# A change to a kernel

A Trainium2 kernel in Tile for eight cores. Each change is traced through the code before it is run; then its result is given, and at the end why.

## The inputs

From the reference program:

~~~python
D_MODEL = 1024
BATCH = 1
SEQ = 256
DEPTH = 2
N_MIXERS = 2
N_GDN_LAYERS = (DEPTH + 1) // 2
N_SB_LAYERS = DEPTH // 2
GDN_HEAD_DIM = 128
GDN_QK_HEADS = D_MODEL // 128
GDN_V_HEADS = 2 * GDN_QK_HEADS
GDN_KEY_DIM = GDN_QK_HEADS * GDN_HEAD_DIM
GDN_VAL_DIM = GDN_V_HEADS * GDN_HEAD_DIM
GDN_CONV_K = 4
GDN_CONV_DIM = 2 * GDN_KEY_DIM + GDN_VAL_DIM
GDN_IN_DIM = GDN_CONV_DIM + GDN_VAL_DIM + 2 * GDN_V_HEADS
GDN_CHUNK = 64
SB_HEAD_DIM = 128
SB_HEADS = D_MODEL // SB_HEAD_DIM
SB_DIM = SB_HEADS * SB_HEAD_DIM
SB_BLOCK = 128
FF_DIM = 7 * D_MODEL // 2
N_EXPERTS = 8
TOP_K = 2
DEEPNORM_ALPHA = (2.0 * DEPTH) ** 0.25
DEEPNORM_BETA = (8.0 * DEPTH) ** -0.25
LN_EPS = 1e-5
RMS_EPS = 1e-6
kernel_name = 'hybrid_gdn_stickbreak_moe_deepnorm'
~~~

The reference program's inputs, by name, type and shape, before any split over the cores:

~~~text
x: bfloat16 [1, 256, 1024]
gdn_w_in: bfloat16 [1, 1024, 6176]
gdn_conv_w: bfloat16 [1, 4, 4096]
gdn_a_log: bfloat16 [1, 16]
gdn_dt_bias: bfloat16 [1, 16]
gdn_norm_w: bfloat16 [1, 128]
gdn_w_out: bfloat16 [1, 2048, 1024]
sb_w_in: bfloat16 [1, 1024, 3072]
sb_w_out: bfloat16 [1, 1024, 1024]
ffn_w_gate: bfloat16 [1, 1024, 3584]
ffn_w_up: bfloat16 [1, 1024, 3584]
ffn_w_down: bfloat16 [1, 3584, 1024]
moe_router: bfloat16 [1, 1024, 8]
moe_w_gate: bfloat16 [1, 8, 1024, 3584]
moe_w_up: bfloat16 [1, 8, 1024, 3584]
moe_w_down: bfloat16 [1, 8, 3584, 1024]
ln_g: bfloat16 [2, 2, 1024]
ln_b: bfloat16 [2, 2, 1024]
~~~

## The kernel

This version passes the check below.

~~~python
from contextlib import ExitStack
import ml_dtypes
import numpy as np
import concourse.bass as bass
import concourse.tile as tile
from concourse import mybir
ALL = ("core_a", "core_b", "hbm")
GROUPS = [list(range(8))]
BF = mybir.dt.bfloat16
F32 = mybir.dt.float32
I32 = mybir.dt.int32
ACT = mybir.ActivationFunctionType
OP = mybir.AluOpType
ALPHA = 4.0 ** 0.25
LN_EPS = 1e-5
RMS_EPS = 1e-6
CAP = 96
CAP2 = 80
FC = 112
SLOT = 24576
LNEXP, SILU = "natural_log_exp_and_others", "silu_and_others"
def input_shard_spec():
    return {
        "ffn_w_gate": (None, None, ALL),
        "ffn_w_up": (None, None, ALL),
        "ffn_w_down": (None, ALL, None),
        "gdn_w_out": (None, ALL, None),
        "sb_w_out": (None, ALL, None),
        "moe_w_gate": (None, ALL, None, None),
        "moe_w_up": (None, ALL, None, None),
        "moe_w_down": (None, ALL, None, None),
    }
def _constants():
    i = np.arange(128)
    r, c = i[:, None], i[None, :]
    cols = [
        (r == c),
        np.ones((128, 128)),
        (r <= c),
        np.ones((128, 128)),
        (r < c),
        -1.0 * (r >= c),
        -1e30 * (r >= c),
    ]
    for m in (1, 2, 4, 8, 16, 32, 64):
        cols.append(-(((c // m) % 2 == 1) & (r // m == c // m - 1)).astype(np.float64))
    return np.concatenate([np.asarray(x, np.float64) for x in cols], axis=1).astype(ml_dtypes.bfloat16)
def kernel(tc: tile.TileContext, ins: dict, outs: list) -> None:
    nc = tc.nc
    out = outs[0]
    V, S, G, T = nc.vector, nc.scalar, nc.gpsimd, nc.tensor
    pid_sp = nc.sync.partition_id()
    pid_act = nc.scalar.partition_id()
    pid_g = nc.gpsimd.partition_id()
    pid_v = nc.vector.partition_id()
    const_dram = nc.inline_tensor(_constants(), name="kconst")
    with ExitStack() as st, ExitStack() as ph:
        cp = st.enter_context(tc.sbuf_pool(name="cp", bufs=1))
        wp = st.enter_context(tc.sbuf_pool(name="wp", bufs=1))
        cm = st.enter_context(tc.sbuf_pool(name="cm", bufs=1))
        ap_ = ph.enter_context(tc.sbuf_pool(name="ph_g", bufs=1))
        def phase(name):
            ph.close()
            return ph.enter_context(tc.sbuf_pool(name=f"ph_{name}", bufs=1, reuse_waits="tile"))
        ps = st.enter_context(tc.psum_pool(name="ps", bufs=8))
        def bank(shape, dt=F32, name="bk"):
            return ps.tile(shape, dt, name=name, tag="bk")
        def wtile(slot, off, shape, name):
            return wp.tile(shape, BF, name=name, offset=slot * SLOT + off)
        def table(name):
            tc.keep_in_program_order(S.preload_act_table_set(name))
        consts = cp.tile([128, 14 * 128], BF, name="consts")
        nc.sync.dma_start(out=consts[:, 0:512], in_=const_dram[:, 0:512])
        ident, ones, uincl, _, ustrict, nlincl, negm = (consts[:, 128 * n:128 * n + 128] for n in range(7))
        xr = wtile(3, 0, [128, 2, 1024], "xr")
        for t in range(2):
            nc.sync.dma_start(out=xr[:, t], in_=ins["x"][0, t * 128:(t + 1) * 128, :])
        w_in = ins["gdn_w_in"][0].rearrange("(k p) f -> p k f", p=128)
        wk = wtile(4, 0, [128, 8, 128], "wk")
        wq = wtile(4, 2048, [128, 8, 128], "wq")
        wv = wtile(4, 4096, [128, 8, 256], "wv")
        wz = wtile(4, 8192, [128, 8, 256], "wz")
        wo = wtile(4, 12288, [128, 2, 1024], "wo")
        wab = cp.tile([128, 8, 4], BF, name="wab")
        rows = cp.tile([1, 4], BF, name="rows")
        cwa = cp.tile([8, 128], BF, name="cwa")
        cwb = cp.tile([9, 128], BF, name="cwb")
        cwd = ins["gdn_conv_w"][0]
        nc.sync.dma_start(out=wk[:], in_=w_in[:, :, bass.ds(pid_sp * 128 + 1024, 128)])
        S.dma_start(out=cwa[0:4], in_=cwd[:, bass.ds(pid_act * 128 + 1024, 128)])
        S.dma_start(out=rows[:, 0:2], in_=ins["gdn_a_log"][:, bass.ds(pid_act * 2, 2)])
        S.dma_start(out=rows[:, 2:4], in_=ins["gdn_dt_bias"][:, bass.ds(pid_act * 2, 2)])
        S.dma_start(out=cwa[4:8], in_=cwd[:, bass.ds(pid_act * 128, 128)])
        G.dma_start(out=cwb[0:4], in_=cwd[:, bass.ds(pid_g * 256 + 2048, 128)])
        G.dma_start(out=cwb[4:8], in_=cwd[:, bass.ds(pid_g * 256 + 2176, 128)])
        G.dma_start(out=cwb[8:9], in_=ins["gdn_norm_w"][:, :])
        nc.sync.dma_start(out=wab[:, :, 0:2], in_=w_in[:, :, bass.ds(pid_sp * 2 + 6144, 2)])
        nc.sync.dma_start(out=wab[:, :, 2:4], in_=w_in[:, :, bass.ds(pid_sp * 2 + 6160, 2)])
        nc.sync.dma_start(out=wq[:], in_=w_in[:, :, bass.ds(pid_sp * 128, 128)])
        nc.sync.dma_start(out=wv[:], in_=w_in[:, :, bass.ds(pid_sp * 256 + 2048, 256)])
        nc.sync.dma_start(out=consts[:, 512:], in_=const_dram[:, 512:])
        nc.sync.dma_start(out=wz[:], in_=w_in[:, :, bass.ds(pid_sp * 256 + 4096, 256)])
        lnr = cp.tile([64, 128], BF, name="lnr")
        nc.sync.dma_start(out=lnr[0:32], in_=ins["ln_g"].rearrange("i j (c p) -> (i j c) p", p=128))
        nc.sync.dma_start(out=lnr[32:64], in_=ins["ln_b"].rearrange("i j (c p) -> (i j c) p", p=128))
        nc.sync.dma_start(out=wo[:], in_=ins["gdn_w_out"][0].rearrange("(k p) d -> p k d", p=128))
        fg = wtile(5, 0, [128, 8, 448], "fg")
        fu = wtile(5, 7168, [128, 8, 448], "fu")
        fd = wtile(5, 14336, [FC, 4, 1024], "fd")
        nc.sync.dma_start(out=fg[:], in_=ins["ffn_w_gate"][0].rearrange("(k p) f -> p k f", p=128))
        nc.sync.dma_start(out=fu[:], in_=ins["ffn_w_up"][0].rearrange("(k p) f -> p k f", p=128))
        nc.sync.dma_start(out=fd[:], in_=ins["ffn_w_down"][0].rearrange("(m p) d -> p m d", p=FC))
        sw = ins["sb_w_in"][0].rearrange("(k p) f -> p k f", p=128)
        swq = wtile(4, 16384, [128, 8, 128], "swq")
        swk = wtile(4, 18432, [128, 8, 128], "swk")
        swv = wtile(4, 20480, [128, 8, 128], "swv")
        swo = wtile(4, 22528, [128, 1024], "swo")
        rt = cp.tile([128, 8, 8], BF, name="rt")
        def load_sb():
            nc.sync.dma_start(out=swk[:], in_=sw[:, :, bass.ds(pid_sp * 128 + 1024, 128)])
            nc.sync.dma_start(out=swq[:], in_=sw[:, :, bass.ds(pid_sp * 128, 128)])
            nc.sync.dma_start(out=swv[:], in_=sw[:, :, bass.ds(pid_sp * 128 + 2048, 128)])
            nc.sync.dma_start(out=swo[:], in_=ins["sb_w_out"][0])
            nc.sync.dma_start(out=rt[:], in_=ins["moe_router"][0].rearrange("(k p) e -> p k e", p=128))
        mwg = ins["moe_w_gate"][0, 0].rearrange("(k p) f -> p k f", p=128)
        mwu = ins["moe_w_up"][0, 0].rearrange("(k p) f -> p k f", p=128)
        mwd = ins["moe_w_down"][0, 0].rearrange("(m p) d -> p m d", p=128)
        order = [0, 1, 2, 3, 5, 4, 6]
        mw = {}
        def load_moe(i, gate=None, slot=None, tag=""):
            s = order[i] % 6 if slot is None else slot
            g = wtile(s, 0, [128, 8, 512], f"mg{tag}{i}")
            u = wtile(s, 8192, [128, 8, 512], f"mu{tag}{i}")
            d = wtile(s, 16384, [128, 4, 1024], f"md{tag}{i}")
            dm = [nc.sync.dma_start(out=g[:], in_=mwg[:, :, i * 512:(i + 1) * 512]),
                  nc.sync.dma_start(out=u[:], in_=mwu[:, :, i * 512:(i + 1) * 512]),
                  nc.sync.dma_start(out=d[:], in_=mwd[:, 4 * i:4 * i + 4])]
            if gate is not None:
                for x in dm:
                    tc.add_manual_dep(x.ins, gate.ins.name, mybir.DependencyInfo(
                        mybir.DependencyClass.Sync, mybir.DependencyReason.DATA), reason="pace")
            mw[i] = (g, u, d)
        epsr = cp.tile([128, 2], F32, name="epsr")
        V.memset(epsr[:, 0:1], RMS_EPS)
        V.memset(epsr[:, 1:2], LN_EPS)
        table(LNEXP)
        def rsqrt(dst, src, eps, scale=1.0):
            S.activation(dst, src, ACT.Ln, bias=epsr[:, eps:eps + 1], scale=scale)
            return S.activation(dst, dst, ACT.Exp, scale=-0.5)
        def silu(dst, src):
            return S.activation(dst, src, ACT.Silu)
        def warm(src, n):
            pw_ = bank([128, 512], F32, "warm")
            for _ in range(n):
                T.matmul(pw_[:, 0:src.shape[1]], src[:, 0:128], src, start=True, stop=True)
            return pw_
        wz0 = wtile(3, 21504, [128, 512], "wz0")
        V.memset(wz0[:], 0.0)
        warm(wz0[:], 8)
        xT = wtile(3, 4096, [128, 8, 256], "xT")
        for t in range(2):
            pt = bank([128, 8, 128], BF, "pt")
            for k in range(8):
                T.transpose(pt[:, k], xr[:, t, k * 128:(k + 1) * 128], ident)
            V.tensor_copy(xT[:, 0:4, t * 128:(t + 1) * 128], pt[:, 0:4])
            S.copy(xT[:, 4:8, t * 128:(t + 1) * 128], pt[:, 4:8])
        pad = ap_.tile([128, 4, 259], BF, name="pad")
        G.memset(pad[:, :, 0:3], 0.0)
        cv = ap_.tile([128, 2, 256], F32, name="cv")
        se = ap_.tile([128, 2, 256], F32, name="se")
        vT = ap_.tile([128, 2, 256], BF, name="vT")
        convs = ((wk, 0), (wq, 0), (wv, 0), (wv, 128))
        cwt = cp.tile([128, 17], F32, name="cwt")
        diag = wtile(3, 17408, [128, 16, 128], "diag")
        def proj(n):
            w, o = convs[n]
            pp = bank([128, 256], F32, "pp")
            for k in range(8):
                T.matmul(pp[:], w[:, k, o:o + 128], xT[:, k], start=(k == 0), stop=(k == 7))
            S.copy(pad[:, n, 3:259], pp[:])
        def conv(n):
            pc = bank([128, 256], F32, "pc")
            for j in range(4):
                T.matmul(pc[:], diag[:, 4 * n + j], pad[:, n, j:j + 256], start=(j == 0), stop=(j == 3))
            return pc
        def silu_le(dst, src, tmp):
            S.activation(tmp, src, ACT.Exp, scale=-1.0)
            V.tensor_scalar(tmp, tmp, 1e18, None, OP.min)
            S.activation(tmp, tmp, ACT.Ln, bias=1.0)
            S.activation(tmp, tmp, ACT.Exp, scale=-1.0)
            V.tensor_tensor(dst, tmp, src, OP.mult)
        sq = ap_.tile([128, 2, 256], BF, name="sq")
        kq = ap_.tile([128, 2, 256], BF, name="kq")
        rn = ap_.tile([128, 2, 256], F32, name="rn")
        def l2norm(n):
            V.tensor_tensor(sq[:, n], cv[:, n], cv[:, n], OP.mult)
            pss = bank([128, 256], F32, "pss")
            T.matmul(pss[:], ones, sq[:, n], start=True, stop=True)
            rsqrt(rn[:, n], pss[:], 0)
            V.scalar_tensor_tensor(kq[:, n], cv[:, n], 1.0 if n == 0 else 128.0 ** -0.5, rn[:, n], OP.mult, OP.mult)
        def diags_of(eng, lo, hi):
            for n in range(lo, hi):
                eng.tensor_scalar(diag[:, n], ident, cwt[:, n:n + 1], None, OP.mult)
        vz = ap_.tile([128, 4, 256], F32, name="vz")
        zs = ap_.tile([128, 2, 256], F32, name="zs")
        def late_evac(n, src):
            V.tensor_scalar(vz[:, n], src, -43.0, None, OP.max)
        def late_silu(n, eng):
            dst = vT[:, n] if n < 2 else zs[:, n - 2]
            tmp = se[:, n % 2]
            S.activation(tmp, vz[:, n], ACT.Exp, scale=-1.0)
            S.activation(tmp, tmp, ACT.Ln, bias=1.0)
            S.activation(tmp, tmp, ACT.Exp, scale=-1.0)
            if n < 2:
                eng.tensor_tensor(dst, tmp, vz[:, n], OP.mult)
            else:
                V.scalar_tensor_tensor(dst, vz[:, n], cwt[:, 16:17], tmp, OP.mult, OP.mult)
        def z_proj(h):
            pp = bank([128, 256], F32, "pz")
            for k in range(8):
                T.matmul(pp[:], wz[:, k, h * 128:(h + 1) * 128], xT[:, k], start=(k == 0), stop=(k == 7))
            late_evac(2 + h, pp[:])
        proj(0)
        p1 = bank([128, 8], BF, "p1")
        T.transpose(p1[:], cwa[:], ident[0:8, 0:8])
        V.tensor_copy(cwt[:, 0:8], p1[:])
        diags_of(V, 0, 4)
        silu_le(cv[:, 0], conv(0)[:], se[:, 0])
        p3 = bank([128, 4], F32, "p3")
        T.matmul(p3[:], ones[0:1, :], rows[:], start=True, stop=True)
        hp = cp.tile([128, 4], F32, name="hp")
        V.tensor_copy(hp[:], p3[:])
        pab = bank([128, 2, 4], F32, "pab")
        for t in range(2):
            for k in range(8):
                T.matmul(pab[:, t], xT[:, k, t * 128:(t + 1) * 128], wab[:, k], start=(k == 0), stop=(k == 7))
        u = ap_.tile([128, 2, 4], F32, name="u")
        V.tensor_scalar(u[:, :, 0:2], pab[:, :, 0:2], -1.0, None, OP.mult)
        V.tensor_tensor(u[:, :, 2:4], pab[:, :, 2:4], hp[:, 2:4].unsqueeze(1).to_broadcast([128, 2, 2]), OP.add)
        nu = ap_.tile([128, 2, 4], F32, name="nu")
        V.scalar_tensor_tensor(nu[:], u[:], -1.0, u[:], OP.mult, OP.min)
        ea = cp.tile([128, 2], F32, name="ea")
        S.activation(ea[:], hp[:, 0:2], ACT.Exp)
        eu = ap_.tile([128, 2, 4], F32, name="eu")
        S.activation(eu[:], nu[:], ACT.Exp)
        lu = ap_.tile([128, 2, 4], F32, name="lu")
        S.activation(lu[:], eu[:], ACT.Ln, bias=1.0)
        sp = ap_.tile([128, 2, 4], F32, name="sp")
        V.scalar_tensor_tensor(sp[:], u[:], 0.0, lu[:], OP.max, OP.add)
        lnb = ap_.tile([128, 2, 2], F32, name="lnb")
        V.tensor_scalar(lnb[:], sp[:, :, 0:2], -1.0, None, OP.mult)
        g = ap_.tile([128, 2, 2], F32, name="g")
        V.scalar_tensor_tensor(g[:], sp[:, :, 2:4], -1.0, ea[:].unsqueeze(1).to_broadcast([128, 2, 2]), OP.mult, OP.mult)
        proj(1)
        diags_of(V, 4, 8)
        p1 = bank([128, 10], BF, "p1b")
        T.transpose(p1[:, 0:9], cwb[:], ident[0:9, 0:9])
        V.tensor_copy(cwt[:, 8:17], p1[:, 0:9])
        diags_of(G, 8, 16)
        l2norm(0)
        pq = conv(1)
        silu_le(cv[:, 1], pq[:], se[:, 1])
        g2 = ap_.tile([128, 2, 2, 2], BF, name="g2")
        V.tensor_copy(g2[:, 0], g[:])
        V.tensor_tensor(g2[:, 1], g[:], g2[:, 0], OP.subtract)
        g2f = ap_.tile([128, 2, 2, 2], F32, name="g2f")
        V.tensor_copy(g2f[:], g2[:])
        pgc = bank([128, 2, 2], F32, "pgc")
        for n in range(2):
            T.matmul(pgc[:, 0], uincl, g2[:, n, 0], start=(n == 0), stop=(n == 1))
        for n in range(2):
            T.matmul(pgc[:, 1], uincl, g2[:, n, 1], start=(n == 0), stop=False)
            T.matmul(pgc[:, 1], ones, g2[:, n, 0], start=False, stop=(n == 1))
        gc = ap_.tile([128, 2, 2], F32, name="gc")
        V.tensor_copy(gc[:], pgc[:])
        gb = wp.tile([128, 2, 2, 2, 128], BF, name="gb", offset=3 * SLOT + 15360)
        pgr = bank([128, 2, 256], F32, "pgr")
        urow = consts[:, 256:512]
        for h in range(2):
            for t in range(2):
                for n in range(2):
                    if h == 0:
                        V.tensor_scalar(gb[:, n, t, h], ones, g2f[:, n, t, h:h + 1], None, OP.mult)
                    else:
                        S.mul(gb[:, n, t, h], ones, g2f[:, n, t, h:h + 1])
            for n in range(2):
                T.matmul(pgr[:, h], gb[:, n, 0, h], urow, start=(n == 0), stop=False)
            for n in range(2):
                T.matmul(pgr[:, h, 128:256], gb[:, n, 1, h], uincl, start=False, stop=(n == 1))
        dt_ = ap_.tile([128, 2, 384], F32, name="dt")
        lgc = ap_.tile([128, 2], F32, name="lgc")
        V.tensor_tensor(lgc[:], lnb[:, 0], gc[:, 0], OP.subtract)
        for h in range(2):
            for t, c in ((0, 0), (1, 256)):
                V.tensor_scalar(dt_[:, h, c:c + 128], pgr[:, h, t * 128:t * 128 + 128], gc[:, t, h:h + 1], 0.0, OP.subtract, OP.min)
            S.activation(dt_[:, h, 128:256], pgr[:, h, 128:256], ACT.Exp, bias=lgc[:, h:h + 1])
            for t, c in ((0, 0), (1, 256)):
                S.activation(dt_[:, h, c:c + 128], dt_[:, h, c:c + 128], ACT.Exp, bias=lnb[:, t, h:h + 1])
        lt = ap_.tile([128, 2, 384], BF, name="lt")
        at = ap_.tile([128, 2, 384], BF, name="at")
        lm = [wtile(3, 8192 + 1024 * n, [128, 2, 2, 128], f"lm{n}") for n in range(7)]
        mk = [consts[:, 896 + 128 * n:1024 + 128 * n].unsqueeze(1).to_broadcast([128, 2, 128]) for n in range(7)]
        chains = [(h, t) for h in range(2) for t in range(2)]
        xx = {}
        def diags(a, h):
            return a[:, h].rearrange("p (b c) -> p b c", c=128)[:, 0:3:2]
        def start_chain(h):
            V.tensor_tensor(lm[0][:, h], diags(lt, h), mk[0], OP.mult)
            for t in range(2):
                x0 = ap_.tile([128, 2, 128], BF, name=f"xx{h}{t}", bufs=2)
                V.tensor_tensor(x0[:, 1], lm[0][:, h, t], ident, OP.add)
                px = bank([128, 128], BF, "px0")
                T.transpose(px[:], x0[:, 1], ident)
                S.copy(x0[:, 0], px[:])
                xx[h, t] = x0
        def scores(n, dst):
            pkk = bank([128, 384], F32, "pkk")
            T.matmul(pkk[:, 0:256], kq[:, 0, 0:128], kq[:, n], start=True, stop=True)
            T.matmul(pkk[:, 256:384], kq[:, 0, 128:256], kq[:, n, 128:256], start=True, stop=True)
            for h in range(2):
                V.tensor_tensor(dst[:, h], pkk[:], dt_[:, h], OP.mult)
                if n == 0:
                    start_chain(h)
        proj(2)
        scores(0, lt)
        for n in range(1, 7):
            for h in range(2):
                (V if n < 3 else G).tensor_tensor(lm[n][:, h], diags(lt, h), mk[n], OP.mult)
        hown = cm.tile([128, 8, 32], F32, name="hown", bufs=2)
        lnt = cp.tile([128, 2, 4, 8], F32, name="lnt")
        p2 = bank([128, 64], BF, "p2")
        for lev in range(1, 7):
            for h, t in chains:
                x0 = xx[h, t]
                x1 = ap_.tile([128, 2, 128], BF, name=f"xx{h}{t}", bufs=2)
                pz = bank([128, 128], F32, "pzz")
                px = bank([128, 2, 128], F32, "px")
                Z = ap_.tile([128, 128], BF, name=f"Z{h}{t}", bufs=2)
                T.matmul(pz[:], lm[lev][:, h, t], x0[:, 0], start=True, stop=True)
                V.tensor_copy(Z[:], pz[:])
                if lev < 6:
                    T.matmul(px[:, 0], ident, x0[:, 0], start=True, stop=False)
                    T.matmul(px[:, 0], x0[:, 1], Z[:], start=False, stop=True)
                    S.copy(x1[:, 0], px[:, 0])
                T.matmul(px[:, 1], ident, x0[:, 1], start=True, stop=False)
                T.matmul(px[:, 1], Z[:], x0[:, 1], start=False, stop=True)
                if h + t < 2:
                    V.tensor_copy(x1[:, 1], px[:, 1])
                else:
                    S.copy(x1[:, 1], px[:, 1])
                xx[h, t] = x1
            if lev == 1:
                proj(3)
            if lev == 2:
                late_evac(0, conv(2)[:])
                l2norm(1)
            if lev == 3:
                late_evac(1, conv(3)[:])
                scores(1, at)
                late_silu(0, V)
            if lev == 5:
                z_proj(1)
                late_silu(2, V)
            if lev == 6:
                late_silu(3, V)
            if lev == 4:
                late_silu(1, V)
                z_proj(0)
                for h in range(2):
                    G.tensor_tensor(diags(at, h), diags(at, h), uincl.unsqueeze(1).to_broadcast([128, 2, 128]), OP.mult)
                V.tensor_copy(hown[:], xT[:, :, bass.ds(pid_v * 32, 32)])
                T.transpose(p2[:], lnr[:], ident[0:64, 0:64])
                V.tensor_copy(lnt[:].rearrange("p a b c -> p (a b c)"), p2[:])
        vr = ap_.tile([128, 2, 2, 128], BF, name="vr")
        pv = bank([128, 2, 2, 128], BF, "pv")
        for t in range(2):
            for h in range(2):
                T.transpose(pv[:, t, h], vT[:, h, t * 128:(t + 1) * 128], ident)
        V.tensor_copy(vr[:], pv[:])
        w_ = ap_.tile([128, 2, 2, 128], BF, name="w_")
        r1 = ap_.tile([128, 2, 128], BF, name="r1")
        osq = ap_.tile([128, 2, 256], BF, name="osq")
        orn = ap_.tile([128, 2, 256], F32, name="orn")
        og = ap_.tile([128, 2, 256], BF, name="og")
        def cp_(h, dst, src):
            (V.tensor_copy if h == 0 else S.copy)(dst, src)
        pw = [bank([128, 3, 128], F32, "pw") for h in range(2)]
        po = [bank([128, 256], F32, "po") for h in range(2)]
        for h in range(2):
            T.matmul(pw[h][:, 0], xx[h, 0][:, 1], vr[:, 0, h], start=True, stop=True)
            cp_(h, w_[:, 0, h], pw[h][:, 0])
        for h in range(2):
            T.matmul(pw[h][:, 1], lt[:, h, 128:256], w_[:, 0, h], start=True, stop=True)
            V.tensor_tensor(r1[:, h], vr[:, 1, h], pw[h][:, 1], OP.subtract)
        for h in range(2):
            T.matmul(pw[h][:, 2], xx[h, 1][:, 1], r1[:, h], start=True, stop=True)
            cp_(h, w_[:, 1, h], pw[h][:, 2])
        for h in range(2):
            T.matmul(po[h][:], w_[:, 0, h], at[:, h, 0:256], start=True, stop=False)
            T.matmul(po[h][:, 128:256], w_[:, 1, h], at[:, h, 256:384], start=False, stop=True)
            S.activation(osq[:, h], po[h][:], ACT.Square)
            V.tensor_tensor(zs[:, h], po[h][:], zs[:, h], OP.mult)
        for h in range(2):
            pos_ = bank([128, 256], F32, "pos_")
            T.matmul(pos_[:], ones, osq[:, h], start=True, stop=True)
            rsqrt(orn[:, h], pos_[:], 0, scale=1.0 / 128)
            V.tensor_tensor(og[:, h], zs[:, h], orn[:, h], OP.mult)
        def evac(i, dst, src):
            if i % 2 == 0:
                V.tensor_copy(dst, src)
            else:
                S.copy(dst, src)
        def out_half(half, lhs, rhs, nk, add=None):
            ysend = add or cm.tile([128, 8, 4, 32], BF, name="ys", bufs=2)
            for j in range(2):
                py = bank([128, 2, 256], F32, "py")
                for mm in range(2):
                    for k in range(nk):
                        T.matmul(py[:, mm], lhs(k, 4 * half + 2 * j + mm), rhs(k), start=(k == 0), stop=(k == nk - 1))
                dst = ysend[:, :, 2 * j:2 * j + 2, :].rearrange("p r m t -> p m r t")
                src = py[:].rearrange("p m (r t) -> p m r t", r=8)
                if add:
                    for mm in range(2):
                        V.tensor_tensor(dst[:, mm], dst[:, mm], src[:, mm], OP.add)
                else:
                    evac(j, dst, src)
            return ysend
        def send_half(name, half, ysend):
            rec = cm.tile([128, 8, 128], BF, name="rec", bufs=2)
            with tc.collective(replica_groups=GROUPS, shared_outs=[rec[:]], sems=1, stream=f"rs_{name}{half}") as cc:
                (s,) = cc.sems
                inc = cc.remote_dma_broadcast_einops(
                    rec[:], ysend[:].rearrange("p r m t -> p r (m t)"), remote_sem=s, rearrange="R P S F -> S P R F")
                cc.wait_inc(s, inc, acquire=[rec[:]])
            return rec
        def out_proj(name, lhs, rhs, nk):
            halves = []
            for half in range(2):
                ysend = out_half(half, lhs, rhs, nk)
                halves.append(send_half(name, half, ysend))
            warm(ysend[:].rearrange("p a b c -> p (a b c)")[:, 0:256], 3)
            return halves
        def reduce_ln(name, idx, recs, hown):
            y = cm.tile([128, 8, 32], F32, name="lny")
            yb = cm.tile([128, 8, 2, 32], BF, name="lnyb")
            pst = bank([128, 2, 32], F32, "pst")
            hf = [slice(0, 4), slice(4, 8)]
            psums = [bank([128, 4, 32], F32, "prs") for _ in range(2)]
            for half in range(2):
                for s_ in range(8):
                    T.matmul(psums[half][:].rearrange("p a b -> p (a b)"), ident, recs[half][:, s_], start=(s_ == 0), stop=(s_ == 7))
            for half in range(2):
                yh = y[:, hf[half]]
                V.scalar_tensor_tensor(yh, hown[:, hf[half]], ALPHA, psums[half][:], OP.mult, OP.add)
                S.copy(yb[:, hf[half], 0], yh)
                V.tensor_tensor(yb[:, hf[half], 1], yh, yh, OP.mult)
                for k in range(4 * half, 4 * half + 4):
                    T.matmul(pst[:], ones, yb[:, k], start=(k == 0), stop=(k == 7))
            st_ = cm.tile([128, 3, 32], F32, name="lnst")
            V.tensor_scalar(st_[:, 0], pst[:, 0], 1.0 / 1024, None, OP.mult)
            V.scalar_tensor_tensor(st_[:, 1], pst[:, 0], -1.0 / 1024, st_[:, 0], OP.mult, OP.mult)
            var = V.scalar_tensor_tensor(st_[:, 2], pst[:, 1], 1.0 / 1024, st_[:, 1], OP.mult, OP.add)
            rsqrt(st_[:, 2], st_[:, 2], 1)
            if idx < 3:
                warm(yb[:].rearrange("p a b c -> p (a b c)")[:, 256:512], 7)
                pw_ = bank([128, 96], F32, "warm")
                stf = st_[:].rearrange("p a b -> p (a b)")
                for _ in range(4):
                    T.matmul(pw_[0:96, :], stf, stf, start=True, stop=True)
            hs = []
            bb = lnt[:, 1, idx].unsqueeze(2).to_broadcast([128, 8, 32])
            with tc.issue_after(var.ins):
                for half in range(2):
                    yh = y[:, hf[half]]
                    V.tensor_tensor(yh, yh, st_[:, 0].unsqueeze(1).to_broadcast([128, 4, 32]), OP.subtract)
                    V.tensor_tensor(yh, yh, lnt[:, 0, idx, hf[half]].unsqueeze(2).to_broadcast([128, 4, 32]), OP.mult)
                for half in range(2):
                    yh = y[:, hf[half]]
                    V.tensor_tensor(yh, yh, st_[:, 2].unsqueeze(1).to_broadcast([128, 4, 32]), OP.mult)
                    o = cm.tile([128, 4, 32], BF, name=f"hs{half}")
                    dst = o[:] if idx < 3 else o[:].rearrange("p (j c) t -> p c j t", j=2)
                    src = [a if idx < 3 else a.rearrange("p (c j) t -> p c j t", j=2) for a in (yh, bb[:, hf[half]])]
                    V.tensor_tensor(dst, src[0], src[1], OP.add)
                    hs.append(o)
            hn = None
            if idx < 3:
                hn = cm.tile([128, 8, 32], F32, name="hown", bufs=2)
                G.tensor_tensor(hn[:], y[:], bb, OP.add)
            return hs, hn
        def gather(name, hs):
            res = []
            for half in range(2):
                hT = cm.tile([128, 8, 4, 32], BF, name=f"hT{half}", bufs=2)
                with tc.collective(replica_groups=GROUPS, shared_outs=[hT[:]], sems=1, stream=f"ag_{name}{half}") as cc:
                    (s,) = cc.sems
                    inc = cc.remote_dma_broadcast_einops(
                        hT[:].rearrange("p r k t -> p r (k t)"), hs[half][:].rearrange("p k t -> p (k t)"),
                        remote_sem=s, repeat="R P F -> S P R F")
                    cc.wait_inc(s, inc, acquire=[hT[:]])
                res.append(hT)
            warm(hs[1][:].rearrange("p a b -> p (a b)"), 14)
            return lambda k: res[k // 4][:, :, k % 4]
        load_sb()
        load_moe(0)
        load_moe(1)
        ys = out_proj("g", lambda k, m: wo[:, k, m * 128:(m + 1) * 128], lambda k: og[:, k], 2)
        hs, hn = reduce_ln("g", 0, ys, hown)
        table(SILU)
        hT = gather("g", hs)
        ap_ = phase("f")
        hid = ap_.tile([FC, 4, 256], BF, name="hid")
        sg = ap_.tile([FC, 4, 256], F32, name="sg")
        first = None
        for j in range(2):
            pg = bank([FC, 2, 256], F32, "pg")
            pu = bank([FC, 2, 256], F32, "pu")
            for w, p in ((fg, pg), (fu, pu)):
                for mm in range(2):
                    m = 2 * j + mm
                    for k in range(8):
                        i = T.matmul(p[:, mm], w[:, k, m * FC:(m + 1) * FC], hT(k), start=(k == 0), stop=(k == 7))
                        first = first or i
            silu(sg[:, 2 * j:2 * j + 2], pg[:])
            V.tensor_tensor(hid[:, 2 * j:2 * j + 2], sg[:, 2 * j:2 * j + 2], pu[:], OP.mult)
        table(LNEXP)
        load_moe(2, first)
        ys = out_proj("f", lambda k, m: fd[:, k, m * 128:(m + 1) * 128], lambda k: hid[:, k], 4)
        hs, hn = reduce_ln("f", 1, ys, hn)
        hT = gather("f", hs)
        ap_ = phase("s")
        slf = cp.tile([128, 2, 128], F32, name="slf")
        G.tensor_copy(slf[:, 0], nlincl)
        G.tensor_scalar(slf[:, 1], ones, -1.0, None, OP.mult)
        qk = ap_.tile([128, 2, 256], BF, name="sqk")
        first = None
        for n, w in enumerate((swk, swq)):
            pp = bank([128, 256], F32, "pq")
            for k in range(8):
                i = T.matmul(pp[:], w[:, k], hT(k), start=(k == 0), stop=(k == 7))
                first = first or i
            if n == 0:
                V.tensor_scalar(qk[:, 0], pp[:], 128.0 ** -0.5, None, OP.mult)
            else:
                S.copy(qk[:, 1], pp[:])
        load_moe(3, first)
        def logits(pa, pb, last):
            for t in range(2):
                T.matmul(pa[:, t], qk[:, 0, t * 128:t * 128 + 128], qk[:, 1, 128:256], start=True, stop=last and t == 0)
                if t == 1:
                    T.matmul(pa[:, 1], ident, negm, start=False, stop=last)
            T.matmul(pb[:], qk[:, 0, 0:128], qk[:, 1, 0:128], start=True, stop=False)
            T.matmul(pb[:], ident, negm, start=False, stop=last)
        za, zb = bank([128, 2, 128], F32, "za"), bank([128, 128], F32, "zb")
        logits(za, zb, True)
        na = ap_.tile([128, 2, 128], F32, name="na")
        nb = ap_.tile([128, 128], F32, name="nb")
        for n_, p in ((na, za), (nb, zb)):
            V.tensor_scalar(n_[:], p[:], 40.0, None, OP.min)
            S.activation(n_[:], n_[:], ACT.Exp)
            S.activation(n_[:], n_[:], ACT.Ln, bias=1.0)
            V.tensor_tensor(n_[:], p[:], n_[:], OP.max)
        la, lb = [bank([128, 128], F32, f"la{t}") for t in range(2)], bank([128, 128], F32, "lb")
        att = ap_.tile([128, 3, 128], BF, name="att")
        for t in range(2):
            T.matmul(la[t][:], qk[:, 0, t * 128:t * 128 + 128], qk[:, 1, 128:256], start=True, stop=False)
        T.matmul(la[1][:], ident, negm, start=False, stop=False)
        T.matmul(lb[:], qk[:, 0, 0:128], qk[:, 1, 0:128], start=True, stop=False)
        T.matmul(lb[:], ident, negm, start=False, stop=False)
        T.matmul(la[1][:], slf[:, 0], na[:, 1], start=False, stop=True)
        T.matmul(la[0][:], slf[:, 1], na[:, 1], start=False, stop=False)
        T.matmul(la[0][:], slf[:, 0], na[:, 0], start=False, stop=True)
        T.matmul(lb[:], slf[:, 0], nb[:], start=False, stop=True)
        S.activation(att[:, 2], la[1][:], ACT.Exp)
        S.activation(att[:, 1], la[0][:], ACT.Exp)
        S.activation(att[:, 0], lb[:], ACT.Exp)
        vt = ap_.tile([128, 256], BF, name="svt")
        pp = bank([128, 256], F32, "pvs")
        for k in range(8):
            T.matmul(pp[:], swv[:, k], hT(k), start=(k == 0), stop=(k == 7))
        V.tensor_copy(vt[:], pp[:])
        vs = ap_.tile([128, 2, 128], BF, name="vs")
        pp = bank([128, 2, 128], BF, "pvs2")
        for t in range(2):
            T.transpose(pp[:, t], vt[:, t * 128:(t + 1) * 128], ident)
        V.tensor_copy(vs[:], pp[:])
        poT = bank([128, 256], F32, "poT")
        T.matmul(poT[:, 128:256], vs[:, 0], att[:, 1], start=True, stop=False)
        T.matmul(poT[:, 128:256], vs[:, 1], att[:, 2], start=False, stop=True)
        T.matmul(poT[:, 0:128], vs[:, 0], att[:, 0], start=True, stop=True)
        oT = ap_.tile([128, 256], BF, name="oT")
        V.tensor_copy(oT[:], poT[:])
        ys = out_proj("s", lambda k, m: swo[:, m * 128:(m + 1) * 128], lambda k: oT[:], 1)
        hs, hn = reduce_ln("s", 2, ys, hn)
        hT = gather("s", hs)
        ap_ = phase("m")
        iota_f = cp.tile([128, max(CAP, CAP2)], F32, name="iota_f")
        G.iota(iota_f[:], pattern=[[1, max(CAP, CAP2)]], base=0, channel_multiplier=0, allow_small_or_imprecise_dtypes=True)
        iota8 = cp.tile([128, 8], F32, name="iota8")
        G.iota(iota8[:], pattern=[[1, 8]], base=0, channel_multiplier=0, allow_small_or_imprecise_dtypes=True)
        pidf = cp.tile([128, 1], F32, name="pidf")
        V.tensor_copy(pidf[:], iota8[:, bass.ds(pid_v, 1)])
        hc = ap_.tile([128, 8, 256], BF, name="hc")
        for k in range(8):
            evac(k, hc[:, k].rearrange("p (r t) -> p r t", r=8), hT(k))
        plg = bank([128, 2, 8], F32, "plg")
        for t in range(2):
            for k in range(8):
                first = T.matmul(plg[:, t], hc[:, k, t * 128:(t + 1) * 128], rt[:, k], start=(k == 0), stop=(k == 7))
        load_moe(4, first)
        load_moe(5, first)
        lg = ap_.tile([128, 2, 8], F32, name="lg")
        V.tensor_copy(lg[:], plg[:])
        hrow = ap_.tile([128, 2, 1024], BF, name="hrow")
        for t in range(2):
            pt = bank([128, 8, 128], BF, "pt2")
            for k in range(8):
                T.transpose(pt[:, k], hc[:, k, t * 128:(t + 1) * 128], ident)
            for j in range(2):
                S.copy(hrow[:, t, 512 * j:512 * j + 512], pt[:, 4 * j:4 * j + 4])
        m8 = ap_.tile([128, 2, 8], F32, name="m8")
        ix = ap_.tile([128, 2, 8], mybir.dt.uint32, name="ix")
        ixf = ap_.tile([128, 2, 2], F32, name="ixf")
        oh = ap_.tile([128, 2, 2], F32, name="oh")
        msk = ap_.tile([128, 2], BF, name="msk")
        for t in range(2):
            V.max(m8[:, t], lg[:, t])
            V.max_index(ix[:, t], m8[:, t], lg[:, t])
        V.tensor_copy(ixf[:], ix[:, :, 0:2])
        V.tensor_scalar(oh[:], ixf[:], pidf[:], None, OP.is_equal)
        V.tensor_tensor(msk[:], oh[:, :, 0], oh[:, :, 1], OP.add)
        ppos = bank([128, 3], F32, "ppos")
        T.matmul(ppos[:, 0:1], ustrict, msk[:, 0:1], start=True, stop=True)
        T.matmul(ppos[:, 1:2], ustrict, msk[:, 1:2], start=True, stop=False)
        T.matmul(ppos[:, 1:2], ones, msk[:, 0:1], start=False, stop=True)
        T.matmul(ppos[:, 2:3], ones, msk[:, 0:1], start=True, stop=False)
        T.matmul(ppos[:, 2:3], ones, msk[:, 1:2], start=False, stop=True)
        posf = ap_.tile([128, 2], F32, name="posf")
        V.scalar_tensor_tensor(posf[:], ppos[:, 0:2], 1.0, msk[:], OP.add, OP.mult)
        V.tensor_scalar(posf[:], posf[:], -1.0, None, OP.add)
        cnt = ap_.tile([1, 1], I32, name="cnt")
        V.tensor_copy(cnt[:], ppos[0:1, 2:3])
        gt = ap_.tile([128, 2, 3], F32, name="gt")
        gate = ap_.tile([128, 2], BF, name="gate")
        V.tensor_tensor(gt[:, :, 2], m8[:, :, 1], m8[:, :, 0], OP.subtract)
        S.activation(gt[:, :, 1], gt[:, :, 2], ACT.Exp)
        table(SILU)
        V.tensor_scalar(gt[:, :, 0], gt[:, :, 1], 1.0, None, OP.add)
        V.reciprocal(gt[:, :, 0], gt[:, :, 0])
        V.tensor_tensor(gt[:, :, 1], gt[:, :, 1], gt[:, :, 0], OP.mult)
        V.tensor_tensor(gt[:, :, 0:2], gt[:, :, 0:2], oh[:], OP.mult)
        V.tensor_tensor(gate[:], gt[:, :, 0], gt[:, :, 1], OP.add)
        def dispatch(base, n, tag):
            P = ap_.tile([128, 2, n], BF, name=f"P{tag}")
            for t in range(2):
                V.tensor_scalar(P[:, t], iota_f[:, 0:n], float(base), posf[:, t:t + 1], OP.add, OP.is_equal)
            xg = ap_.tile([128, 8, n], BF, name=f"xg{tag}")
            for half in range(2):
                pxg = bank([128, 4, n], F32, "pxg")
                for k in range(4):
                    kk = 4 * half + k
                    for t in range(2):
                        T.matmul(pxg[:, k], hrow[:, t, kk * 128:(kk + 1) * 128], P[:, t], start=(t == 0), stop=(t == 1))
                evac(half, xg[:, 4 * half:4 * half + 4], pxg[:])
            pgs = bank([n, 1], F32, "pgs")
            for t in range(2):
                T.matmul(pgs[:], P[:, t], gate[:, t:t + 1], start=(t == 0), stop=(t == 1))
            gs = ap_.tile([n, 1], F32, name=f"gs{tag}")
            V.tensor_copy(gs[:], pgs[:])
            pS = bank([n, 2, 128], BF, "pS")
            for t in range(2):
                T.transpose(pS[:, t], P[:, t], ident)
            Sm = ap_.tile([n, 256], BF, name=f"Sm{tag}")
            V.tensor_copy(Sm[:], pS[:].rearrange("p t c -> p (t c)"))
            return xg, gs, Sm
        def slice_hidden(i, xg, n):
            wg, wu, _ = mw[i]
            pg = bank([128, 4, n], F32, "mpg")
            pu = bank([128, 4, n], F32, "mpu")
            for w, p in ((wg, pg), (wu, pu)):
                for m in range(4):
                    for k in range(8):
                        T.matmul(p[:, m], w[:, k, m * 128:(m + 1) * 128], xg[:, k], start=(k == 0), stop=(k == 7))
            sg = ap_.tile([128, 4, n], F32, name="msg", tag=f"msg{n}", bufs=2)
            hd = ap_.tile([128, 4, n], BF, name="mhd", tag=f"mhd{n}", bufs=2)
            silu(sg[:], pg[:])
            V.tensor_tensor(hd[:], sg[:], pu[:], OP.mult)
            return hd
        def slice_down(i, hd, pd, first, last):
            wd = mw[i][2]
            for k in range(4):
                for m in range(8):
                    T.matmul(pd[m // 4][:, m % 4], wd[:, k, m * 128:(m + 1) * 128], hd[:, k],
                             start=(first and k == 0 and m % 4 == 0), stop=(last and k == 3), skip_group_check=True)
        def slots_out(pd, gs, n, tag):
            yt = ap_.tile([128, 8, n], BF, name=f"yt{tag}")
            ysl = ap_.tile([n, 1024], BF, name=f"ysl{tag}")
            for j in range(2):
                evac(j, yt[:, 4 * j:4 * j + 4], pd[j][:])
            for j in range(2):
                pyt = bank([n, 4, 128], BF, "pyt")
                for m in range(4):
                    T.transpose(pyt[:, m], yt[:, 4 * j + m], ident)
                src = pyt[:].rearrange("p a b -> p (a b)")
                if j == 0:
                    V.tensor_scalar(ysl[:, 0:512], src, gs[:], None, OP.mult)
                else:
                    S.mul(ysl[:, 512:1024], src, gs[:])
            return ysl
        count = nc.values_load(cnt[:], min_val=0, max_val=256)
        xg, gs, Sm = dispatch(0, CAP, "")
        pd = [bank([128, 4, CAP], F32, f"mpd{j}") for j in range(2)]
        prev = None
        for n, i in enumerate(range(7)):
            hd = slice_hidden(i, xg, CAP)
            if prev is not None:
                slice_down(prev[0], prev[1], pd, n == 1, False)
            if n == 0:
                load_moe(6)
            prev = (i, hd)
        table(LNEXP)
        slice_down(prev[0], prev[1], pd, False, True)
        ysl = slots_out(pd, gs, CAP, "")
        ysm = [out_half(half, lambda e, m: ysl[:, m * 128:(m + 1) * 128], lambda e: Sm[:], 1) for half in range(2)]
        with tc.If(count > CAP):
            rest = [dispatch(base, CAP2, f"o{n}") for n, base in enumerate(range(CAP, 256, CAP2))]
            og_ = wtile(1, 0, [128, 8, 512], "og_")
            ou_ = wtile(1, 8192, [128, 8, 512], "ou_")
            od_ = wtile(1, 16384, [128, 4, 1024], "od_")
            ya = [wp.tile([CAP2, 1024], F32, name=f"ya{n}", offset=2 * SLOT + 4096 * n) for n in range(len(rest))]
            for t in ya:
                V.memset(t[:], 0.0)
            with tc.For_i(0, 7, 1) as it:
                nc.sync.dma_start(out=og_[:], in_=mwg[:, :, bass.ds(it * 512, 512)])
                nc.sync.dma_start(out=ou_[:], in_=mwu[:, :, bass.ds(it * 512, 512)])
                nc.sync.dma_start(out=od_[:], in_=mwd[:, bass.ds(it * 4, 4)])
                for n, (xg2, _, _) in enumerate(rest):
                    pg, pu = (bank([CAP2, 512], F32, "opg") for _ in range(2))
                    for w, p in ((og_, pg), (ou_, pu)):
                        for k in range(8):
                            T.matmul(p[:], xg2[:, k], w[:, k], start=(k == 0), stop=(k == 7))
                    sg = wp.tile([CAP2, 512], F32, name="osg", offset=2 * SLOT + 8192)
                    hr = wp.tile([CAP2, 512], BF, name="ohr", offset=2 * SLOT + 10240)
                    hd = wp.tile([128, 4, CAP2], BF, name="ohd", offset=2 * SLOT + 11264)
                    silu(sg[:], pg[:])
                    V.tensor_tensor(hr[:], sg[:], pu[:], OP.mult)
                    pt = bank([128, 4, CAP2], BF, "opt")
                    for k in range(4):
                        T.transpose(pt[:, k], hr[:, k * 128:(k + 1) * 128], ident[0:CAP2, 0:CAP2])
                    V.tensor_copy(hd[:], pt[:])
                    for j in range(2):
                        pd2 = bank([CAP2, 512], F32, "opd")
                        for k in range(4):
                            T.matmul(pd2[:], hd[:, k], od_[:, k, j * 512:(j + 1) * 512], start=(k == 0), stop=(k == 3))
                        yj = ya[n][:, j * 512:(j + 1) * 512]
                        V.tensor_tensor(yj, yj, pd2[:], OP.add)
            for n, (_, gs2, Sm2) in enumerate(rest):
                yo = wp.tile([CAP2, 1024], BF, name="yo", offset=2 * SLOT + 12288)
                V.tensor_scalar(yo[:], ya[n][:], gs2[:], None, OP.mult)
                for half in range(2):
                    out_half(half, lambda e, m: yo[:, m * 128:(m + 1) * 128], lambda e: Sm2[:], 1, add=ysm[half])
        ys = [send_half("m", half, ysm[half]) for half in range(2)]
        pw_ = warm(ysm[1][:].rearrange("p a b c -> p (a b c)")[:, 0:256], 3)
        S.copy(epsr[0:1, 0:1], pw_[0:1, 0:1])
        table(LNEXP)
        hs, hn = reduce_ln("m", 3, ys, hn)
        rows_ = out[0].rearrange("(r t) (c p) -> c t r p", r=8, c=4)
        orow = [ap_.tile([64, 256], BF, name=f"orow{half}") for half in range(2)]
        for half in range(2):
            pf = bank([64, 2, 128], BF, "pf")
            for j in range(2):
                T.transpose(pf[:, j], hs[half][:, 2 * j:2 * j + 2].rearrange("p c t -> p (c t)"), ident)
            evac(half, orow[half][:], pf[:].rearrange("p a b -> p (a b)"))
        fin = [ap_.tile([64, 8, 256], BF, name=f"fin{half}") for half in range(2)]
        for half in range(2):
            with tc.collective(replica_groups=GROUPS, shared_outs=[fin[half][:]], sems=1, stream=f"fin{half}") as cc:
                (s,) = cc.sems
                inc = cc.remote_dma_broadcast_einops(fin[half][:], orow[half][:], remote_sem=s, repeat="R P F -> S P R F")
                cc.wait_inc(s, inc, acquire=[fin[half][:]])
        for half in range(2):
            for c in range(2):
                (nc.sync if c == 0 else nc.scalar).dma_start(out=rows_[2 * half + c], in_=fin[half][32 * c:32 * c + 32])
~~~

## The check

Each version is built for the chip and then run in the instruction-level simulator with its race detector on. The run must end, and the outputs must be finite and agree with the reference within bounds. A version can fail by a data race, a semaphore race, a deadlock, NaN or inf, wrong values, a read of memory that it has not written, or a refusal by the build. The simulator fills memory that was never written with NaN and refuses most reads of bytes that still belong to an earlier tile. Tile gives a tile its slot at its first write; tiles of one tag take their slots in the order in which the code first writes them, while other ready work may be reordered; a deadlock over slots is found when the kernel is built.

## Change 1, to the kernel above

~~~diff
--- before.py
+++ after.py
@@ -14,8 +14,8 @@
 ALPHA = 4.0 ** 0.25
 LN_EPS = 1e-5
 RMS_EPS = 1e-6
-CAP = 96
-CAP2 = 80
+CAP = 128
+CAP2 = 128
 FC = 112
 SLOT = 24576
 LNEXP, SILU = "natural_log_exp_and_others", "silu_and_others"
@@ -637,8 +637,9 @@
         posf = ap_.tile([128, 2], F32, name="posf")
         V.scalar_tensor_tensor(posf[:], ppos[:, 0:2], 1.0, msk[:], OP.add, OP.mult)
         V.tensor_scalar(posf[:], posf[:], -1.0, None, OP.add)
-        cnt = ap_.tile([1, 1], I32, name="cnt")
-        V.tensor_copy(cnt[:], ppos[0:1, 2:3])
+        cnt = ap_.tile([1, 2], I32, name="cnt")
+        V.tensor_scalar(cnt[:, 1:2], ppos[0:1, 2:3], 1.0, float(CAP), OP.max, OP.min)
+        V.tensor_copy(cnt[:, 0:1], ppos[0:1, 2:3])
         gt = ap_.tile([128, 2, 3], F32, name="gt")
         gate = ap_.tile([128, 2], BF, name="gate")
         V.tensor_tensor(gt[:, :, 2], m8[:, :, 1], m8[:, :, 0], OP.subtract)
@@ -679,23 +680,24 @@
             for w, p in ((wg, pg), (wu, pu)):
                 for m in range(4):
                     for k in range(8):
-                        T.matmul(p[:, m], w[:, k, m * 128:(m + 1) * 128], xg[:, k], start=(k == 0), stop=(k == 7))
-            sg = ap_.tile([128, 4, n], F32, name="msg", tag=f"msg{n}", bufs=2)
+                        T.matmul(live(p[:, m]), w[:, k, m * 128:(m + 1) * 128], live(xg[:, k]), start=(k == 0), stop=(k == 7))
+            sg, up = sgu[i % 2], sgu[2]
             hd = ap_.tile([128, 4, n], BF, name="mhd", tag=f"mhd{n}", bufs=2)
-            silu(sg[:], pg[:])
-            V.tensor_tensor(hd[:], sg[:], pu[:], OP.mult)
+            silu(sg[:].shape_from_register(shape_s), pg[:].shape_from_register(shape_s))
+            V.tensor_copy(up[:].shape_from_register(shape_v), pu[:].shape_from_register(shape_v))
+            V.tensor_tensor(hd[:], sg[:], up[:], OP.mult)
             return hd
         def slice_down(i, hd, pd, first, last):
             wd = mw[i][2]
             for k in range(4):
                 for m in range(8):
-                    T.matmul(pd[m // 4][:, m % 4], wd[:, k, m * 128:(m + 1) * 128], hd[:, k],
+                    T.matmul(live(pd[m // 4][:, m % 4]), wd[:, k, m * 128:(m + 1) * 128], live(hd[:, k]),
                              start=(first and k == 0 and m % 4 == 0), stop=(last and k == 3), skip_group_check=True)
         def slots_out(pd, gs, n, tag):
-            yt = ap_.tile([128, 8, n], BF, name=f"yt{tag}")
             ysl = ap_.tile([n, 1024], BF, name=f"ysl{tag}")
             for j in range(2):
-                evac(j, yt[:, 4 * j:4 * j + 4], pd[j][:])
+                o, i = (a.shape_from_register((shape_v, shape_s)[j]) for a in (yt[:, 4 * j:4 * j + 4], pd[j][:]))
+                V.tensor_copy(o, i) if j == 0 else S.activation(o, i, ACT.Copy)
             for j in range(2):
                 pyt = bank([n, 4, 128], BF, "pyt")
                 for m in range(4):
@@ -706,19 +708,32 @@
                 else:
                     S.mul(ysl[:, 512:1024], src, gs[:])
             return ysl
-        count = nc.values_load(cnt[:], min_val=0, max_val=256)
+        count = nc.values_load(cnt[:, 0:1], min_val=0, max_val=256)
+        used = nc.values_load(cnt[:, 1:2], min_val=1, max_val=CAP)
+        shape_t, shape_v, shape_s = T.shape_register(0), V.shape_register(0), S.shape_register(0)
+        yt = ap_.tile([128, 8, CAP], BF, name="yt")
+        G.memset(yt[:], 0.0)
+        sgu = [ap_.tile([128, 4, CAP], F32, name=f"sgu{a}") for a in range(3)]
+        for a in sgu:
+            G.memset(a[:], 0.0)
+        def live(a):
+            return a.shape_from_register(shape_t)
+        tc.keep_in_program_order(V.move_shape([shape_v], [[(1, used), (CAP, 4)]]))
+        tc.keep_in_program_order(S.move_shape([shape_s], [[(1, used), (CAP, 4)]]))
         xg, gs, Sm = dispatch(0, CAP, "")
         pd = [bank([128, 4, CAP], F32, f"mpd{j}") for j in range(2)]
-        prev = None
-        for n, i in enumerate(range(7)):
-            hd = slice_hidden(i, xg, CAP)
-            if prev is not None:
-                slice_down(prev[0], prev[1], pd, n == 1, False)
-            if n == 0:
-                load_moe(6)
-            prev = (i, hd)
-        table(LNEXP)
-        slice_down(prev[0], prev[1], pd, False, True)
+        streamed = tc.keep_in_program_order(T.move_shape([shape_t], [[(1, used)]]))
+        with tc.issue_after(streamed.ins):
+            prev = None
+            for n, i in enumerate(range(7)):
+                hd = slice_hidden(i, xg, CAP)
+                if prev is not None:
+                    slice_down(prev[0], prev[1], pd, n == 1, False)
+                if n == 0:
+                    load_moe(6)
+                prev = (i, hd)
+            table(LNEXP)
+            slice_down(prev[0], prev[1], pd, False, True)
         ysl = slots_out(pd, gs, CAP, "")
         ysm = [out_half(half, lambda e, m: ysl[:, m * 128:(m + 1) * 128], lambda e: Sm[:], 1) for half in range(2)]
         with tc.If(count > CAP):
~~~

### Trace

1. The hunks, in order.
 - Constants: `CAP` 96→128 and `CAP2` 80→128. Every `[.., n]` tile, `iota_f`, the P/xg/Sm tiles and the overflow `wp` tiles follow.
 - `cnt` becomes `[1, 2]`: column 1 holds the count clamped to 1..128, column 0 the raw count.
 - `slice_hidden`: the matmuls go through `live(...)`, the `msg` tag becomes `sgu[i % 2]`, and `pu` is first copied to `sgu[2]`; silu and the copy take register shapes.
 - `slice_down`: `live` on `pd` and `hd`.
 - `slots_out`: `yt` is now outer, and the evacuations take register shapes.
 - Set-up: `used`, three shape registers, memsets of `yt` and `sgu`, three `move_shape` instructions, and `issue_after(streamed.ins)` around the slice loop.

2. PSUM sizes. `mpg` and `mpu` are 4*128*4 = 2048 B, exactly one bank. `pxg` and `mpd` are also 2048 B, `pyt` and `opt` are 1024 B, `opg` and `opd` are 2048 B. `pd` holds two of eight slots during the loop and each slice takes two more, as before. A matmul output `p[:, m]` covers at most 128 columns of one bank.

3. Overflow tiles in slot 2. `range(128, 256, 128)` gives one base, so `rest` has one entry. `ya0` is 0..4096, `osg` is 128 partitions of 2048 B at 8192..10240, `ohr` 10240..11264, `ohd` 4*128*2 = 1024 B at 11264..12288, `yo` 12288..14336. None overlap. Slots 0..127 and 128..255 together cover all 256 tokens.

4. SBUF space, with 32 B rounding. `wp`: 6*24576 = 147456. `cm`: hown 2048, ys 4096, rec 4096, lny 1024, lnyb 1024, lnst 384, hs 512, hT 8192, in all 21376. `cp`: consts 3584, slf 1024, iota_f 512 and the small tiles 1504, in all 6624. These make 175456.
 Phase "m": hc 4096, hrow 4096, small tiles 416, P/xg/gs/Sm 3104, mhd 2048, ysl 2048, yt 2048, sgu 6144, the overflow dispatch 3104, orow 1024, fin 8192: 36320. The sum is 211776 against 224 - 16, about 208 KiB.
 Phase "g" by the same sum is 36736 and now sits beside a `cp` 128 B larger: 212192. Both fit, with about 1,000 and 600 bytes to spare, so this is narrow but not over.

5. `cnt`. `V.tensor_scalar(cnt[:, 1:2], ppos[0:1, 2:3], 1.0, float(CAP), OP.max, OP.min)` has one PSUM input and an SBUF output, which VectorE may do. Count 0 gives 1, 70 gives 70, 200 gives 128. Both columns are written before the two `values_load` calls read them, and `max_val=CAP` agrees with the clamp.

6. Do partly written banks get read beyond `used`? Take used = 70. The gate matmul writes columns 0..69 of each of four groups in `pg`. silu reads `[(1, used), (CAP, 4)]`: step 1 count 70, then step 128 count 4. The group stride of `[128, 4, 128]` is 128, so exactly the written columns are read. `pu` into `up` uses the same shape. `V.tensor_tensor(hd[:], sg[:], up[:], OP.mult)` reads all 512 elements, but columns 70..127 hold zeros from `G.memset(a[:], 0.0)`, since no later write reaches them. So `hd` is finite everywhere.

7. Trips with the shared buffers. i = 0 uses sgu[0], i = 1 sgu[1], i = 3 sgu[1], i = 6 sgu[0]; `up` is sgu[2] every time. The copy for slice 1 must follow slice 0's product, which reads `up`: both are VectorE accesses to one tracked tile, and Tile adds the write-after-read dependency. silu of slice 2 into sgu[0] waits for slice 0's product in the same way. Less overlap is the only cost. `mhd128` keeps two slots: hd of slice 2 needs hd of slice 0, whose last reader `slice_down` comes at n = 1. No cycle.

8. Accumulation in `pd`. `start=(first and k == 0 and m % 4 == 0)` issues one clearing matmul per bank, at m = 0 and m = 4. The Trainium skill's PSUM page says such a matmul clears the bits of the whole 2 KiB bank over the written quadrants, whichever bytes it writes. So m = 1..3 overwrite on their live columns at k = 0, then add. Only 70 columns are touched instead of 128; the clearing does not depend on that. Later slices pass first=False with the same `used`, so no new columns appear midway. `used` never changes within the run.

9. `slots_out`. `yt[:, 4*j:4*j+4]` starts at element 512*j with stride 128, matching the register shape; `pd[j]` likewise. Unwritten columns of `yt` are zeros from the GpSimd memset (SBUF, legal). The transposes read full 128-column rows, all finite. `slots_out` is called once, so the single `yt` has no second user. For slots past the count, P is zero, hence `gs` and `Sm` rows are zero. `S.activation(o, i, ACT.Copy)` reads PSUM and writes SBUF; the ScalarE page lists copy in every table set, so the preceding `table(LNEXP)` does not harm it.

10. Can an instruction run before its shape register is set? TensorE: `streamed` is kept in program order, and `with tc.issue_after(streamed.ins)` ties each TensorE instruction in the loop to it, covering every `live` matmul. The block adds no edge on VectorE or ScalarE. Their two `move_shape` calls use `keep_in_program_order`, the same call that `table` uses. Besides, the first users of `shape_s` and `shape_v` read `pg` and `pu`, which depend on matmuls behind `dispatch`, while the moves need only `used`. Whether register dependences are tracked further is not printed; the printed code places each move ahead of its users. Registers are written once, so no later rewrite can race.

11. `load_moe(6)` inside the block still targets slot 0 before `slice_down(0)` is written. Tile's release of `d0` depends on all accessors, so the DMA waits for those matmuls; those matmuls do not need tile 6. The block's edges concern TensorE only and point backwards. No deadlock.

12. The If. `count` is the unclamped column, so `count > CAP` still fires at 129. `dispatch(128, 128, "o0")` allocates its own names, the loop uses static shapes, and `out_half(..., add=ysm[half])` is unchanged. The broadcast sizes and semaphores are untouched.

13. Weighing. No read past the live columns was found, and no new unordered pair. The riskiest new access is the full-width read of `sg` and `up` (with the transposes of `yt`), closed by the three-tile `G.memset` loop and `G.memset(yt[:], 0.0)`. What remains uncertain is the ordering of the VectorE and ScalarE shape moves and the roughly 600 to 1,000 bytes of SBUF left. The forecast is that the version passes.

Verdict before the run: it passes the check (chance of passing: 81 in 100).

### Result

The version passed the check.

## Why change 1 passed

A near version read memory that it had not written, or went out of bounds:

~~~text
concourse.bass_interp.WorkerFailure: Worker process crashed during simulation: 1 (exit code 1), 2 (exit code 1), 3 (exit code 1), 4 (exit code 1), 5 (exit code 1), 6 (exit code 1), 7 (exit code 1), 8 (exit code 1)
Worker 1 raised RuntimeError: Attempt to read data for psum tensor mpg_1613 (id: 141) accessed memory that's potentially conflicting with
- py_1312 (line 67, id: 122)
(The other workers' errors are in this exception's `raised`, and on stderr.)
~~~

From that version to this one:

~~~diff
--- before.py
+++ after.py
@@ -682,8 +682,9 @@
                     for k in range(8):
                         T.matmul(live(p[:, m]), w[:, k, m * 128:(m + 1) * 128], live(xg[:, k]), start=(k == 0), stop=(k == 7))
-            sg = ap_.tile([128, 4, n], F32, name="msg", tag=f"msg{n}", bufs=2)
+            sg, up = sgu[i % 2], sgu[2]
             hd = ap_.tile([128, 4, n], BF, name="mhd", tag=f"mhd{n}", bufs=2)
-            silu(sg[:], pg[:])
-            V.tensor_tensor(hd[:], sg[:], pu[:], OP.mult)
+            silu(sg[:].shape_from_register(shape_s), pg[:].shape_from_register(shape_s))
+            V.tensor_copy(up[:].shape_from_register(shape_v), pu[:].shape_from_register(shape_v))
+            V.tensor_tensor(hd[:], sg[:], up[:], OP.mult)
             return hd
         def slice_down(i, hd, pd, first, last):
@@ -713,4 +714,7 @@
         yt = ap_.tile([128, 8, CAP], BF, name="yt")
         G.memset(yt[:], 0.0)
+        sgu = [ap_.tile([128, 4, CAP], F32, name=f"sgu{a}") for a in range(3)]
+        for a in sgu:
+            G.memset(a[:], 0.0)
         def live(a):
             return a.shape_from_register(shape_t)
~~~

The change streams only `used` columns through the matmuls: `live(p[:, m])` writes columns 0 to `used` - 1 of each of the four 128-column groups of a bank. The remaining columns still hold an earlier `bk` tile. The most fragile place is therefore the evacuation in `slice_hidden`.

The near version evacuated whole tiles: `silu(sg[:], pg[:])` and a product over `pu[:]`. The message names a read of `mpg` that met bytes of `py`, the `out_half` tile of the same tag. The message does not print the instruction, but in that version the silu is the only one that evacuates `pg`. The rule, from the checker, is that a read of a tile may, in most cases, cover only bytes written under that tile.

Here `pg` and `pu` are read through `[(1, used), (CAP, 4)]`, exactly the written columns. The product still spans all 512 elements, but it reads SBUF tiles `sg` and `up`, whose dead columns are zeros from `for a in sgu:` with `G.memset(a[:], 0.0)`. `yt` is covered the same way by its own memset and register-shaped evacuations. In the kernel before the change, the full-width matmuls wrote every column, so the whole-tile reads were safe.

The trace in hindsight. The forecast was right. Step 6 decided it: the register shape reads exactly the written columns and the memset fills the rest; step 9 does the same for `yt`. The recounts agree: 211776 and 212192 bytes against about 212,800, a spare of about 1,000 and 600.

Step 10 rested partly on a guess, since "the moves need only `used`" makes an early issue likely but orders nothing, and how register dependences are tracked is not printed. The pass settles, for the simulator, the order of the shape moves and the SBUF fit. A run of the near version on a chip: not run.

To carry over. When matmuls are narrowed to a runtime column count, check every reader of those PSUM tiles: each may read only that count unless the tile's other columns were filled beforehand, and a later full-width read in most cases needs a tile whose other columns were filled beforehand.
